# A change to a kernel

A Trainium2 kernel in Tile. Each change is traced through the code before it is run; then its result is given, and at the end why.

## The inputs

From the reference program:

~~~python
D_MODEL = 1024
BATCH = 1
SEQ = 256
DEPTH = 4
GRID_W = 64
CTX_LEN = 256
N_MIXERS = 3
D_FF = 4 * D_MODEL
RMS_EPS = 1e-6
ROPE_BASE = 10000.0
Q_BLOCK = 128
FOURIER_GROUPS = 4
DIFF_HEADS = D_MODEL // 128
DIFF_HEAD_DIM = D_MODEL // (2 * DIFF_HEADS)
DIFF_V_DIM = 2 * DIFF_HEAD_DIM
MLA_HEADS = 16
MLA_NOPE_DIM = 64
MLA_ROPE_DIM = 32
MLA_V_DIM = 64
MLA_Q_RANK = 256
MLA_KV_RANK = 128
MLA_DOWN = MLA_Q_RANK + MLA_KV_RANK + MLA_ROPE_DIM
N_FOURIER = (DEPTH + 2) // 3
N_DIFF = (DEPTH + 1) // 3
N_MLA = DEPTH // 3
DEPTH_2 = 1
N_META = 16
MIX_WIDTH = D_MODEL
POOL_WIDTH = MIX_WIDTH // 2
POOL_WINDOWS = (2, 4, 8, 16)
N_POOL_GROUPS = 4
POOL_GROUP = POOL_WIDTH // N_POOL_GROUPS
GLA_HEADS = 4
GLA_VDIM = MIX_WIDTH - POOL_WIDTH
GLA_HEAD_V = GLA_VDIM // GLA_HEADS
GLA_KDIM = GLA_VDIM // 2
GLA_HEAD_K = GLA_KDIM // GLA_HEADS
GATE_RANK = 16
GATE_NORMALIZER = 16.0
CHUNK = 64
N_GROUPS = 4
EXPERTS_PER_GROUP = 4
N_EXPERTS = N_GROUPS * EXPERTS_PER_GROUP
EPS = 1e-6
def setup_inputs(seed=0):
    out = dict(first_inputs(seed))
    for name, value in second_inputs(seed + 1).items():
        if name != "x":
            out[name + "_2"] = value
    return out
def setup_inputs(seed=0):
    import zlib
    import numpy as np
    out = dict(_drawn_inputs(seed))
    spreads = {}
    factors = {'diff_lambda_q1': 7.6,
     'diff_subln_g': 3.131,
     'mla_q_norm_g': 8.0,
     'mla_kv_norm_g': 8.0,
     'b_router_group_2': 21.829,
     'b_router_expert_2': 4.819}
    for name, (base, spread) in spreads.items():
        noise = np.random.default_rng([zlib.crc32(name.encode()), seed]).standard_normal(out[name].shape)
        drawn = base * np.exp(spread * noise) if base else spread * noise
        out[name] = __import__('jax').numpy.asarray(drawn.astype(out[name].dtype))
    for name, factor in factors.items():
        out[name] = (out[name] * factor).astype(out[name].dtype)
    return out
~~~

## The kernel

This version passes the check below. Parts that the changes do not touch are left out, as marked.

~~~python
import math
from contextlib import ExitStack
import numpy as np
import concourse.bass as bass
import concourse.tile as tile
from concourse import mybir
from concourse.masks import make_identity
F32 = mybir.dt.float32
F32R = mybir.dt.float32r
I32 = mybir.dt.int32
AF = mybir.ActivationFunctionType
ALU = mybir.AluOpType
AX = mybir.AxisListType
PSUM = bass.MemoryType.PSUM
P = 128
D = 1024
NT = D // P
LAT = 256
TOK = 512
FF = 4096
EPS = 1e-6
UC = 1024
# ... lines 23 to 30 left out
def _rows(w, kt):
    n = w.shape[1]
    return w.reshape(kt, P, n).transpose(1, 0, 2).reshape(P, kt * n)
def _cols(v):
    v = v.reshape(v.shape[:-1] + (v.shape[-1] // P, P))
    return np.moveaxis(v, -1, 0)
# ... lines 37 to 42 left out
def _weight_units(stages):
    u = []
    def mt(name, layer, m, n=P, kt=8, c0=None):
        c0 = m * P if c0 is None else c0
        u.append((kt * n, lambda i: _rows(i[name][layer][:, c0:c0 + n], kt)))
    def mlp(l):
        def a(c):
            for m in range(4 * c, 4 * c + 4):
                mt("mlp_w1", l, m)
        def b(c):
            for q in range(4):
                u.append((UC, lambda i, q=q: _rows(
                    i["mlp_w2"][l][c * 512:(c + 1) * 512, q * 256:(q + 1) * 256], 4)))
        a(0)
        for c in range(8):
            if c + 1 < 8:
                a(c + 1)
            b(c)
    for l in stages:
        if l == 4:
            second_units(u, mt)
            continue
        j = l // 3
        if KINDS[l] == "fourier":
            idx = _fourier_rows()
            for m in range(8):
                u.append((UC, lambda i, m=m, j=j: _rows(i["fourier_w"][j][idx, m * P:(m + 1) * P], 8)))
        elif KINDS[l] == "diff":
            for h in range(8):
                for s in range(3):
                    mt("diff_w_qkv", j, s * 8 + h)
            for m in range(8):
                mt("diff_w_o", j, m)
# ... lines 76 to 91 stand in the diff
        mt("w_in_2", 0, m)
    u.append((512, lambda i: i["pool_w_2"][0].transpose(1, 0, 2).reshape(P, 512)))
    for m in range(8):
        mt("w_out_2", 0, m)
    u.append((160, lambda i: _rows(np.concatenate(
        [i["w_router_group_2"][0], i["w_router_expert_2"][0]], axis=1), 8)))
    def gu(e):
        for m in range(2):
            for name in ("w_expert_gate_2", "w_expert_up_2"):
                u.append((UC, lambda i, n=name, m=m: _rows(i[n][0, e][:, m * P:(m + 1) * P], 8)))
    def dn(e):
        for q in range(2):
            u.append((UC, lambda i, q=q: _rows(
                i["w_expert_down_2"][0, e][:, q * 512:(q + 1) * 512], 2)))
    gu(0)
    for e in range(16):
        if e + 1 < 16:
            gu(e + 1)
        dn(e)
def _rope(rows, dim):
    n = dim // 4
    f = np.float32(10000.0) ** (-np.arange(n, dtype=np.float32) / np.float32(n))
    t = np.arange(rows * 64)
    ang = np.stack([(t // 64).astype(np.float32)[None] * f[:, None],
                    (t % 64).astype(np.float32)[None] * f[:, None]])
    cos, sin = np.cos(ang), np.sin(ang)
    c = np.stack([cos, cos], axis=1).reshape(dim, -1)
    s = np.stack([-sin, sin], axis=1).reshape(dim, -1)
    return c.astype(np.float32), s.astype(np.float32)
def _tables():
    t = {}
    k = np.arange(256)
    ang = 2 * np.pi * (k[:, None] * k[None, :] % 256) / 256
    cos, sin = np.cos(ang) / 16, np.sin(ang) / 16
    nyq = np.where(k % 2 == 0, 1.0, -1.0)[:, None] / 16
    s0 = sin[:, :P].copy()
    s0[:, 0] = 0
    c2 = np.concatenate([cos[:, :P], s0, nyq, np.zeros((256, 1))], axis=1)
    t["dft_ch"] = _rows(c2, 2).astype(np.float32)
    t["dft_seq"] = _rows(np.concatenate([cos, sin], axis=1), 2).astype(np.float32)
    m1 = np.ones((P, 2), np.float32)
# ... lines 133 to 136 left out
    t["rope_diff"] = np.concatenate([np.tile(c, (2, 1)), np.tile(s, (2, 1))], axis=1)
    c, s = _rope(4, 32)
    t["rope_mla"] = np.concatenate([np.tile(c, (4, 1)), np.tile(s, (4, 1))], axis=1)
    start = np.ones((P, SEQ2), np.float32)
    start[:, [0] + [e + 1 for e in CHUNK_ENDS[:-1]]] = 0
    t["chunk_start"] = start
    i = np.arange(P)
    causal = (i[:, None] <= i[None, :]) & (i[:, None] // 64 == i[None, :] // 64)
    t["causal"] = np.tile(causal.astype(np.int32)[:, None, :], (1, 4, 1)).reshape(P, 512)
    return t
def prepare(i, stages=ALL):
    a = dict(_tables())
    a["x0"] = _rows(np.concatenate([i["x"][0], i["ctx"][0]], axis=0).T, 8)
    a["cond"] = _cols(np.stack([i["c"][0], i["c_ctx"]])).transpose(0, 2, 1)
# ... lines 151 to 167 left out
    rb = np.concatenate([i["b_router_group_2"][0], i["b_router_expert_2"][0]])
    a["route_b"] = np.broadcast_to(rb[None], (P, 20))
    units = _weight_units(stages)
    ws = np.zeros((len(units), P, UC), np.float32)
# ... lines 172 to 175 left out
class Weights:
# ... lines 177 to 189 left out
    def piece(s):
# ... lines 191 to 197 left out
        step = 512 if w > 512 else w
        c = slice(s.part * step, min(w, (s.part + 1) * step))
        hi, lo = s.hl[u]
# ... lines 201 to 208 left out
    def tick(s, n=2):
        for _ in range(n):
            if not s.piece():
                break
    def take(s):
        u = s.taken
        while s.done <= u:
            assert s.piece()
        s.taken += 1
        return s.hl[u]
    def free(s, n=1):
        for _ in range(n):
            del s.hl[s.freed]
            s.freed += 1
class Builder:
    def __init__(s, ctx, tc, a, out, stages, dump):
# ... lines 225 to 227 left out
        s.fix = ctx.enter_context(tc.tile_pool(name="fix", bufs=1))
        s.ps = ctx.enter_context(tc.tile_pool(name="ps", bufs=1, space=PSUM))
# ... lines 230 to 239 left out
        s.ident = s.fix.tile([P, P], F32, name="ident")
# ... lines 241 to 245 left out
        s.thirty_r = s.fix.tile([P, P], F32R, name="thirty_r")
        nc.vector.tensor_copy(s.thirty_r, s.thirty)
        s.eps = s.fix.tile([P, 1], F32, name="eps")
# ... lines 249 to 256 left out
    def const(s, name, shape, pool=None, dt=F32):
# ... lines 258 to 261 left out
        src = s.a[name]
        if len(src.shape) == 3:
            src = src.rearrange("p a b -> p (a b)")
        s.nc.sync.dma_start(v, src)
        return t
    def bank(s, name, shape=None, tag="g"):
        return s.ps.tile(shape or [P, TOK], F32, name=name, tag="g", bufs=8)
    def split(s, src, hi, lo):
        s.nc.scalar.copy(hi, src)
        s.nc.vector.tensor_sub(lo, src, hi.bitcast(F32))
    def mm(s, out, terms, start=True, stop=True):
        n = len(terms)
        for i, (lh, ll, rh, rl) in enumerate(terms):
            f, l = start and i == 0, stop and i == n - 1
            s.nc.tensor.matmul(out, lh, rh, start=f, stop=False)
            s.nc.tensor.matmul(out, lh, rl, start=False, stop=False)
            s.nc.tensor.matmul(out, ll, rh, start=False, stop=l)
# ... lines 279 to 288 left out
    def row_rsqrt(s, acc, n, ch, name):
        nc = s.nc
        st = s.bank(f"st_{name}", tag="aux")
        toks = [(t, min(P, n - t * P)) for t in range((n + P - 1) // P)]
        for t, k in toks:
            nc.tensor.matmul(st[:k, 2 * t:2 * t + 2], acc[:, t * P:t * P + k], s.ones[:, 0:2], start=True, stop=True)
        rs = s.fix.tile([P, 4], F32, name=f"rs_{name}", tag="rs", bufs=4)
        full = n // P
        stv = st[:, 0:8].rearrange("p (t r) -> p t r", r=2)[:, :, 0]
        for rows, cols in [(P, slice(0, full))] + ([(n % P, slice(full, full + 1))] if n % P else []):
            nc.scalar.activation(rs[:rows, cols], stv[:rows, cols], AF.Sqrt, bias=s.eps[:rows], scale=1.0 / ch)
            nc.vector.reciprocal(rs[:rows, cols], rs[:rows, cols])
        r = s.bank(f"r_{name}")
        for t, k in toks:
            nc.tensor.matmul(r[:, t * P:t * P + k], rs[:k, t:t + 1].to_broadcast([k, P]), s.ident[:k, :k],
                             start=True, stop=True)
        return r
# ... lines 306 to 319 left out
    def mod_steps(s, l, pool):
# ... lines 321 to 333 left out
        for c in range(3):
# ... lines 335 to 346 left out
            tp = s.bank(f"modtp{l}_{c}", tag="aux")
# ... lines 348 to 365 left out
    def gemm_k8(s, n, evac, groups, src=None, m=P):
        hi, lo = src or (s.hhi, s.hlo)
        idx = 0
        for g in groups:
            us = [s.w.take() for _ in range(g)]
            pss = [s.bank(f"gk{idx + q}") for q in range(g)]
            for k in range(NT):
                for (wh, wl), ps in zip(us, pss):
                    c = slice(k * m, (k + 1) * m)
                    s.mm(ps[:m, :n], [(wh[:, c], wl[:, c], hi[:, k, :n], lo[:, k, :n])],
                         start=k == 0, stop=k == NT - 1)
            s.w.free(g)
            for q in range(g):
                evac(idx + q, pss[q])
                s.w.tick(2)
            idx += g
    def mlp(s, l, n, filler):
        nc = s.nc
        modt = s.modt[l]
        with s.tc.tile_pool(name=f"mlp{l}", bufs=1) as ph:
# ... lines 386 to 388 left out
            def up(c):
                hid[c] = tuple(ph.tile([P, 4, n], F32R, name=f"hid{q}_{c}", tag=f"hid{q}", bufs=2)
                               for q in range(2))
                def evac(m, ps):
# ... lines 393 to 399 left out
            def down(c):
                hi, lo = hid.pop(c)
                for q in range(4):
                    wh, wl = s.w.take()
# ... lines 404 to 425 left out
    def fourier(s, l, n, fill):
        nc, j = s.nc, l // 3
        modt = s.modt[l]
        with s.tc.tile_pool(name=f"four{l}", bufs=1) as ph:
# ... lines 430 to 432 left out
            for name, w in (("dft_ch", 516), ("dft_seq", 1024)):
                raw = ph.tile([P, 1024], F32, name=f"raw_{name}", tag="rawtab", bufs=1)
                nc.sync.dma_start(raw[:, :w], s.a[name])
                hi = ph.tile([P, w], F32R, name=f"{name}_hi")
                lo = ph.tile([P, w], F32R, name=f"{name}_lo")
# ... lines 438 to 447 left out
            def stage1(g):
                hi = ph.tile([P, nt, 258], F32R, name=f"abh{g}", tag="abh", bufs=2)
                lo = ph.tile([P, nt, 258], F32R, name=f"abl{g}", tag="abl", bufs=2)
# ... lines 451 to 458 left out
            def stage2(g):
                hi, lo = ab.pop(g)
                pp, pq = s.bank(f"p{g}"), s.bank(f"q{g}")
                for q, c in s.streams(n):
                    s.mm(pp[:, c], [(hi[:, 2 * q + t, 0:P], lo[:, 2 * q + t, 0:P], sqh[:, t, 0:256], sql[:, t, 0:256])
                                    for t in range(2)])
                for q, c in s.streams(n):
                    main = [(hi[:, 2 * q + t, P:256], lo[:, 2 * q + t, P:256], sqh[:, t, 256:512], sql[:, t, 256:512])
                            for t in range(2)]
                    s.mm(pq[:, c], main[:1], stop=False)
                    s.mm(pq[0:1, c], [(hi[:, 2 * q + t, 256:257], lo[:, 2 * q + t, 256:257], sqh[:, t, 0:256],
                                       sql[:, t, 0:256]) for t in range(2)], start=False, stop=False)
                    s.mm(pq[:, c], main[1:], start=False)
                sp = ph.tile([P, n], F32, name="sp", tag="sp", bufs=1)
                sq = ph.tile([P, n], F32, name="sq2", tag="sq2", bufs=1)
                nc.scalar.copy(sp, pp[:, :n])
                nc.scalar.copy(sq, pq[:, :n])
                for k, (src, sc, other) in enumerate(((sq, 1, pp), (sp, 0, pq))):
                    f = s.fix.tile([P, TOK], F32, name="f", tag="tmp", bufs=4)
                    nc.vector.scalar_tensor_tensor(f[:, :n], src, m1[:, sc:sc + 1], other[:, :n],
                                                   op0=ALU.mult, op1=ALU.add)
                    s.split(f[:, :n], fhi[:, 2 * g + k], flo[:, 2 * g + k])
            stage1(0)
            for g in range(4):
# ... lines 483 to 485 left out
                s.w.tick(2)
            for _ in fill:
                pass
            nc.vector.tensor_mul(gb, modt[:, 16:24, :], fb[:, j, :].unsqueeze(2).to_broadcast([P, NT, 2]))
            def evac(ct, ps):
                t = s.fix.tile([P, TOK], F32, name="y", tag="tmp", bufs=4)
                for q, c in s.streams(n):
                    nc.scalar.activation(t[:, c], ps[:, c], AF.Identity, bias=gb[:, ct, q:q + 1],
                                         scale=modt[:, 16 + ct, q:q + 1])
                nc.vector.tensor_add(s.x[:, ct, :n], s.x[:, ct, :n], t[:, :n])
                s.sq_acc(s.x[:, ct, :n], n)
            s.gemm_k8(n, evac, (3, 1, 1, 1, 1, 1), src=(fhi, flo))
    def diff(s, l, n, fill):
# ... lines 499 to 502 left out
        with s.tc.tile_pool(name="diff", bufs=1) as ph:
            rope = s.const("rope_diff", [P, 2 * LAT], ph)
            subg = s.const("subln", [P, 1], ph)
            lamv = s.const("lam", [P, 4, 64], ph)
            nc.vector.tensor_mul(lamv[:, 0:2], lamv[:, 0:2], lamv[:, 2:4])
            lam = ph.tile([P, 4], F32, name="lam")
            nc.vector.reduce_sum(lam[:, 0:2], lamv[:, 0:2], axis=AX.X)
            nc.scalar.activation(lam[:, 0:2], lam[:, 0:2], AF.Exp)
            nc.vector.tensor_sub(lam[:, 2:3], lam[:, 1:2], lam[:, 0:1])
            nc.vector.tensor_scalar(lam[:, 2:3], lam[:, 2:3], -LAM_INIT, None, op0=ALU.add)
            nlam = lam[:, 2:3]
            nc.vector.tensor_scalar(subg, subg, 1 - LAM_INIT, None, op0=ALU.mult)
            s.modulated(n, s.amod[l][:, 0], modt[:, 0:8], "diff")
            o = ph.tile([P, 8, TOK], F32, name="o")
            qk, vt, pp, stat = {}, {}, {}, {}
            swap = [i ^ 16 for i in range(32)]
            scale = 64 ** -0.5
            units = []
            def project(h, which):
                wh, wl = s.w.take()
                ps = s.bank(f"pj{h}{which}")
                s.mm(ps, [(wh[:, k * P:(k + 1) * P], wl[:, k * P:(k + 1) * P], s.hhi[:, k], s.hlo[:, k])
# ... lines 525 to 531 stand in the diff
                    return r
                hi, lo = qk[h, which] = tuple(ph.tile([P, TOK], F32R, name=f"qk{h}{which}{q}", tag=f"qk{which}{q}",
                                                      bufs=2) for q in range(2))
                sw = ph.tile([P, LAT], F32, name="sw", tag="sw", bufs=1)
                nc.vector.stream_shuffle(sw, r[:, :LAT], swap)
                nc.vector.tensor_mul(r[:, :LAT], r[:, :LAT], rope[:, :LAT])
                nc.vector.tensor_mul(sw, sw, rope[:, LAT:])
                nc.vector.tensor_add(r[:, :LAT], r[:, :LAT], sw)
                s.split(r, hi, lo)
                s.w.tick(2)
            def v_turn(h, r):
                tp = s.bank(f"vt{h}")
                for k in range(4):
                    nc.tensor.transpose(tp[:, k * P:(k + 1) * P], r[:, k * P:(k + 1) * P], s.ident)
                s.split(tp.rearrange("p (k e) -> p k e", k=4), *vt[h])
            def softmax(h, qt):
# ... lines 548 to 573 stand in the diff
                key = "l" if qt < 2 else "c"
                if (h, key) not in pt:
                    pt[h, key] = tuple(ph.tile([P, nk, LAT], F32R, name=f"pt{key}{h}{q}", tag=f"pt{key}{q}", bufs=1)
                                       for q in range(2))
                p = pp.pop((h, qt))
                tp = s.bank(f"tp{h}{qt}")
                for k in range(nk):
                    nc.tensor.transpose(tp[:, k * P:(k + 1) * P], p[:, k * P:(k + 1) * P], s.ident)
                hi, lo = pt[h, key]
                c = slice((qt % 2) * P, (qt % 2) * P + P)
                s.split(tp[:, :nk * P].rearrange("p (k e) -> p k e", k=nk), hi[:, :, c], lo[:, :, c])
            def pv(h):
                ps = s.bank(f"o{h}")
                vh, vl = vt.pop(h)
                (lh, ll), (ch, cl) = pt.pop((h, "l")), pt.pop((h, "c"))
                s.mm(ps[:, :LAT], [(vh[:, k], vl[:, k], lh[:, k], ll[:, k]) for k in range(4)])
                s.mm(ps[:, LAT:], [(vh[:, k + 2], vl[:, k + 2], ch[:, k], cl[:, k]) for k in range(2)])
                nc.scalar.copy(o[:, h], ps)
            ss = {}
            def sumsq(h):
                q = s.fix.tile([P, TOK], F32, name="osq", tag="tmp", bufs=4)
                nc.scalar.activation(q, o[:, h], AF.Square)
                if h % 4 == 0:
                    ss[h // 4] = s.bank(f"ss{h}", tag="aux")
                j = h % 4
                nc.tensor.matmul(ss[h // 4][32 * j:32 * j + 32, :], s.ones, q, start=True, stop=True,
                                 skip_group_check=True)
# ... lines 601 to 653 stand in the diff
            pass
        modt = s.modt[l]
        with s.tc.tile_pool(name="mla", bufs=1) as ph:
            rope = s.const("rope_mla", [P, 2 * LAT], ph)
# ... lines 658 to 678 stand in the diff
            for q in range(2):
                nc.vector.tensor_copy(cq[:, q], pss[q][:, :LAT])
            a2 = s.fix.tile([P, TOK], F32, name="a2", tag="acc", bufs=2)
            nc.scalar.activation(a2, cq.rearrange("p a b -> p (a b)"), AF.Square)
            nc.vector.tensor_add(a2[:, :LAT], a2[:, :LAT], a2[:, LAT:])
            rkv = s.row_rsqrt(a1, TOK, P, "kv")
            t = s.fix.tile([P, TOK], F32, name="ckn", tag="tmp", bufs=4)
            nc.vector.scalar_tensor_tensor(t, ckv, gkv, rkv, op0=ALU.mult, op1=ALU.mult)
            kvh, kvl = (ph.tile([P, TOK], F32R, name=f"kv{q}") for q in range(2))
            s.split(t, kvh, kvl)
            rq = s.row_rsqrt(a2, LAT, 2 * P, "q")
            cqh, cql = (ph.tile([P, 2, LAT], F32R, name=f"cq{q}") for q in range(2))
            for q in range(2):
                t = s.fix.tile([P, TOK], F32, name="cqn", tag="tmp", bufs=4)
# ... lines 693 to 766 stand in the diff
                    nc.tensor.transpose(tp[:, k * P:(k + 1) * P], p[:, k * P:(k + 1) * P], s.ident)
                hi, lo = pt[h]
# ... lines 769 to 801 stand in the diff
            s.h = ph.tile([P, NT, SEQ2], F32, name="h2")
            s.yhi = ph.tile([P, NT, LAT], F32R, name="yhi")
            s.ylo = ph.tile([P, NT, LAT], F32R, name="ylo")
            nc.sync.dma_start(s.h[:, :, 0:META], s.a["meta"].rearrange("p (c t) -> p c t", c=NT))
            x = slice(META, SEQ2)
            r = s.rstd(LAT, "final")
            for ct in range(NT):
                nc.vector.scalar_tensor_tensor(s.h[:, ct, x], s.x[:, ct, :LAT], s.g_last[:, 0, ct:ct + 1], r[:, :LAT],
                                               op0=ALU.mult, op1=ALU.mult)
                s.sq_acc(s.h[:, ct], SEQ2)
            s.gained(s.h, SEQ2, 1, "mix2")
            with s.tc.tile_pool(name="mixers", bufs=1) as mx:
                s.mixers(mx)
            def evac(ct, ps):
                nc.vector.tensor_add(s.h[:, ct, x], ps[:, :LAT], s.h[:, ct, x])
                s.sq_acc(s.h[:, ct, x], LAT)
            s.gemm_k8(LAT, evac, (3, 1, 1, 1, 1, 1), src=(s.yhi, s.ylo))
            s.gained(s.h[:, :, x], LAT, 2, "ffn2")
            with s.tc.tile_pool(name="moe", bufs=1) as mo:
                s.moe(mo)
            r = s.rstd(LAT, "out")
            for ct in range(NT):
                t = s.fix.tile([P, TOK], F32, name="out", tag="tmp", bufs=4)
                nc.vector.scalar_tensor_tensor(t[:, :LAT], s.h[:, ct, x], s.g_last[:, 3, ct:ct + 1], r[:, :LAT],
                                               op0=ALU.mult, op1=ALU.mult)
                nc.sync.dma_start(s.out[:, ct * LAT:(ct + 1) * LAT], t[:, :LAT])
    def gained(s, src, n, g, name):
        r = s.rstd(n, name)
        for ct in range(NT):
            t = s.fix.tile([P, TOK], F32, name="t", tag="tmp", bufs=4)
            s.nc.vector.scalar_tensor_tensor(t[:, :n], src[:, ct], s.g_last[:, g, ct:ct + 1], r[:, :n],
                                             op0=ALU.mult, op1=ALU.mult)
            s.split(t[:, :n], s.hhi[:, ct, :n], s.hlo[:, ct, :n])
    def mixers(s, mx):
# ... lines 836 to 843 left out
        x = slice(META, SEQ2)
        wh, wl = s.w.take()
        ps = s.bank("glr")
        s.mm(ps[:16, :SEQ2], [(wh[:, k * 16:(k + 1) * 16], wl[:, k * 16:(k + 1) * 16], s.hhi[:, k, :SEQ2],
                               s.hlo[:, k, :SEQ2]) for k in range(NT)])
        s.w.free()
        glr = new([16, SEQ2], "glr")
        nc.scalar.copy(glr, ps[:16, :SEQ2])
# ... lines 852 to 855 left out
        def gates():
            for i in range(2):
                ps = s.bank(f"gate{i}")
                nc.tensor.matmul(ps[:, :SEQ2], gup[:, i * P:(i + 1) * P], glr, start=True, stop=True)
                z, t = (s.fix.tile([P, TOK], F32, name=n, tag="tmp", bufs=4) for n in ("z", "lt"))
                nc.scalar.activation(z[:, :SEQ2], ps[:, :SEQ2], AF.Identity, bias=gb[:, i:i + 1])
                nc.scalar.activation(t[:, :SEQ2], z[:, :SEQ2], AF.Abs)
                nc.scalar.activation(t[:, :SEQ2], t[:, :SEQ2], AF.Exp, scale=-1.0)
                nc.scalar.activation(t[:, :SEQ2], t[:, :SEQ2], AF.Ln, bias=1.0)
# ... lines 865 to 873 left out
            for i in range(2):
                c0 = 0
                for c, c1 in enumerate(CHUNK_ENDS[:4]):
                    nc.scalar.activation(ke[:, i, c0:c1 + 1], b[:, i, c0:c1 + 1], AF.Exp, scale=-1.0 / 16,
                                         bias=bl[:, i, c:c + 1])
                    c0 = c1 + 1
        def tile8(m):
            wh, wl = s.w.take()
# ... lines 882 to 890 left out
        k32 = [None, None]
# ... lines 892 to 909 left out
        def turn(src, j, dst, dstm):
            c = slice(j * P, (j + 1) * P)
            tp = s.bank(f"t2_{j}")
            nc.tensor.transpose(tp[:16, 0:P], src[:, 0:16], s.ident)
            for t in range(2):
                nc.tensor.transpose(tp[:, (t + 1) * P:(t + 2) * P], src[:, META + t * P:META + (t + 1) * P], s.ident)
            nc.scalar.copy(dstm[:, c], tp[:16, 0:P])
            nc.scalar.copy(dst[:, :, c], tp[:, P:3 * P].rearrange("p (t e) -> p t e", t=2))
        vs = []
# ... lines 919 to 936 left out
        sc = new([P, 4, 2, P], "sc")
# ... lines 938 to 947 left out
        st = new([P, 2, 4, P], "st")
        banks = []
        for q, (rows, src, vals) in enumerate(((slice(0, 16), kem, vm), (slice(0, 64), ket[:, 0], v[:, 0]),
                                               (slice(64, P), ket[:, 0], v[:, 0]), (slice(0, 64), ket[:, 1], v[:, 1]))):
# ... lines 952 to 966 left out
        ss = s.bank("ss2", tag="aux")
# ... lines 968 to 978 left out
            q = s.fix.tile([P, TOK], F32, name="osq", tag="tmp", bufs=4)
# ... lines 980 to 982 left out
        rn = new([P, LAT], "rn2")
# ... lines 984 to 1008 left out
            t = s.fix.tile([P, TOK], F32, name="on", tag="tmp", bufs=4)
# ... lines 1010 to 1014 left out
        wh, wl = s.w.take()
# ... lines 1016 to 1019 left out
            t = s.fix.tile([P, TOK], F32, name="py", tag="tmp", bufs=4)
# ... lines 1021 to 1023 left out
    def first_of_max(s, pool, sel, val, mx, name):
        nc = s.nc
        nc.vector.tensor_tensor(sel, val, mx.unsqueeze(2).to_broadcast([P, 2, 4]), op=ALU.is_equal)
        free = pool.tile([P, 2], F32, name=f"free_{name}")
# ... lines 1028 to 1032 left out
    def route(s, mo):
        nc = s.nc
        rb = s.const("route_b", [P, 20], mo)
        new = lambda shape, name: mo.tile([P] + shape, F32, name=name)
        wh, wl = s.w.take()
# ... lines 1038 to 1047 left out
        nc.vector.reduce_max(mx, gl, axis=AX.X)
# ... lines 1049 to 1052 left out
        nc.vector.reduce_sum(pg, ex, axis=AX.X)
# ... lines 1054 to 1063 left out
        nc.vector.reduce_max(m1, sel, axis=AX.X)
        s.first_of_max(mo, o1, sel, m1, "e1")
        nc.vector.scalar_tensor_tensor(t4, o1, -1e30, sel, op0=ALU.mult, op1=ALU.add)
        nc.vector.reduce_max(m2, t4, axis=AX.X)
# ... lines 1068 to 1082 left out
        tp = s.bank("combt")
# ... lines 1084 to 1087 left out
    def moe(s, mo):
# ... lines 1089 to 1098 left out
        turn = ["g", "g", "mod", "aux"]
        n_bank = [0]
        def bank(name):
            n_bank[0] += 1
            return s.bank(name, tag=turn[n_bank[0] % 4])
        def up(e):
            hi, lo = hid[e] = tuple(mo.tile([P, 2, LAT], F32R, name=f"hid{q}", tag=f"hid{q}", bufs=2) for q in range(2))
            cb = None
            for m in range(2):
                pss = []
                for j in range(2):
                    wh, wl = s.w.take()
# ... lines 1111 to 1129 left out
        def down(e):
            hi, lo = hid.pop(e)
            for q in range(2):
                wh, wl = s.w.take()
                for m in range(4):
                    mt = 4 * q + m
# ... lines 1136 to 1147 left out
        for mt in range(NT):
# ... lines 1149 to 1151 left out
    def run(s):
        nc, st = s.nc, s.stages
# ... lines 1154 to 1199 left out
~~~

## The check

Each version is built for the chip and then run in the instruction-level simulator with its race detector on. The run must end, and the outputs must be finite and agree with the reference within bounds. A version can fail by a data race, a semaphore race, a deadlock, NaN or inf, wrong values, a read of memory that it has not written, or a refusal by the build. The simulator fills memory that was never written with NaN and refuses most reads of bytes that still belong to an earlier tile. Tile gives a tile its slot at its first write; tiles of one tag take their slots in the order in which the code first writes them, while other ready work may be reordered; a deadlock over slots is found when the kernel is built.

## Change 1, to the kernel above

~~~diff
--- before.py
+++ after.py
@@ -76,16 +76,26 @@
         else:
             for m in range(3):
                 mt("mla_w_down", j, m)
-            mt("mla_w_down", j, None, 32, c0=384)
-            ukv = lambda i: i["mla_w_ukv"][0].reshape(P, 16, 2, 64)
-            u.append((UC, lambda i: ukv(i)[:, :, 1].reshape(P, UC)))
-            u.append((UC, lambda i: ukv(i)[:, :, 0].reshape(P, UC)))
+            u.append((512, lambda i: _rows(_rope_pair(i["mla_w_down"][0][:, 384:416]), 8)))
             for q in range(4):
-                u.append((768, lambda i, q=q: _rows(i["mla_w_uq"][0][:, q * 384:(q + 1) * 384], 2)))
+                u.append((UC, lambda i, q=q: _rows(_mla_q(i["mla_w_uq"][0], q), 2)))
+                u.append((512, lambda i, q=q: _mla_kv(i["mla_w_ukv"][0], q)))
             for m in range(8):
                 mt("mla_w_o", j, m)
         mlp(l)
     return u
+def _rope_pair(w):
+    return np.concatenate([w, w[:, np.arange(32) ^ 8]], axis=1)
+def _mla_q(w, q):
+    w = w.reshape(256, 16, 96)
+    out = []
+    for h in range(4 * q, 4 * q + 4):
+        parts = [w[:, h, :64], w[:, h, 64:], w[:, h, 64 + (np.arange(32) ^ 8)]]
+        out += parts if h % 2 == 0 else parts[::-1]
+    return np.concatenate(out, axis=1)
+def _mla_kv(w, q):
+    w = w.reshape(P, 16, 2, 64)[:, 4 * q:4 * q + 4]
+    return np.concatenate([w[:, :, 0].reshape(P, 256), w[:, :, 1].reshape(P, 256)], axis=1)
 def second_units(u, mt):
     mt("w_in_2", 0, None, 16, c0=2048)
     for m in (6, 7, 4, 5, 8, 9, 10, 11, 12, 13, 14, 15, 0, 1, 2, 3):
@@ -525,7 +535,10 @@
                           for k in range(NT)])
                 s.w.free()
                 r = ph.tile([P, TOK], F32, name="pr", tag="pr", bufs=2)
-                nc.scalar.copy(r, ps)
+                if which == 0:
+                    nc.scalar.activation(r, ps, AF.Copy, scale=scale)
+                else:
+                    nc.scalar.copy(r, ps)
                 if which == 2:
                     vt[h] = tuple(ph.tile([P, 4, P], F32R, name=f"v{h}{q}", tag=f"v{q}", bufs=3) for q in range(2))
                     s.w.tick(2)
@@ -548,26 +561,28 @@
                 (qh, ql), (kh, kl) = qk[h, 0], qk[h, 1]
                 keys = slice(0, TOK) if qt < 2 else slice(LAT, TOK)
                 nk = keys.stop - keys.start
-                st = ph.tile([P, 8], F32, name="st", tag="st", bufs=3)
+                st = ph.tile([P, 6], F32, name="st", tag="st", bufs=4)
                 c = slice(qt * P, (qt + 1) * P)
+                if qt < 2:
+                    sc = [s.bank(f"s{h}{qt}{m}") for m in range(2)]
+                else:
+                    ps = s.bank(f"s{h}{qt}")
+                    sc = [ps[:, :LAT], ps[:, LAT:]]
                 e = []
-                sc = []
                 for m in range(2):
                     r = slice(64 * m, 64 * m + 64)
-                    ps = s.bank(f"s{h}{qt}{m}")
-                    sc.append(ps)
-                    s.mm(ps[:, :nk], [(qh[r, c], ql[r, c], kh[r, keys], kl[r, keys])])
-                    nc.vector.reduce_max(st[:, m:m + 1], ps[:, :nk], axis=AX.X)
-                nc.vector.tensor_scalar(st[:, 2:4], st[:, 0:2], -scale, None, op0=ALU.mult)
+                    s.mm(sc[m], [(qh[r, c], ql[r, c], kh[r, keys], kl[r, keys])])
+                    if qt < 2:
+                        nc.vector.reduce_max(st[:, m:m + 1], sc[m], axis=AX.X, negate=True)
+                if qt >= 2:
+                    nc.vector.reduce_max(st[:, 0:2], ps.rearrange("p (m k) -> p m k", m=2), axis=AX.X, negate=True)
                 for m in range(2):
                     e.append(ph.tile([P, TOK], F32, name=f"e{m}", tag=f"e{m}", bufs=2 - m))
-                    nc.scalar.activation(e[m][:, :nk], sc[m][:, :nk], AF.Exp, bias=st[:, 2 + m:3 + m], scale=scale,
-                                         accum_out=st[:, 4 + m:5 + m])
-                nc.vector.reciprocal(st[:, 6:8], st[:, 4:6])
-                nc.vector.tensor_mul(st[:, 7:8], st[:, 7:8], nlam)
-                nc.vector.tensor_scalar(e[1][:, :nk], e[1][:, :nk], st[:, 7:8], None, op0=ALU.mult)
+                    nc.scalar.activation(e[m][:, :nk], sc[m], AF.Exp, bias=st[:, m:m + 1], accum_out=st[:, 2 + m:3 + m])
+                nc.vector.reciprocal(st[:, 4:6], st[:, 2:4])
+                nc.vector.tensor_scalar(e[1][:, :nk], e[1][:, :nk], st[:, 5:6], nlam, op0=ALU.mult, op1=ALU.mult)
                 p = pp[h, qt] = ph.tile([P, nk], F32, name=f"p{h}{qt}", tag=f"p{qt}", bufs=2)
-                nc.vector.scalar_tensor_tensor(p, e[0][:, :nk], st[:, 6:7], e[1][:, :nk], op0=ALU.mult, op1=ALU.add)
+                nc.vector.scalar_tensor_tensor(p, e[0][:, :nk], st[:, 4:5], e[1][:, :nk], op0=ALU.mult, op1=ALU.add)
             pt = {}
             def turn(h, qt):
                 nk = 4 if qt < 2 else 2
@@ -601,53 +616,56 @@
             rn = {}
             def rnorm(g):
                 r = ph.tile([P, TOK], F32, name="rn", tag="e0", bufs=2)
-                nc.scalar.activation(r, ss[g], AF.Sqrt, bias=s.eps, scale=1.0 / P)
-                nc.vector.reciprocal(r, r)
+                rows = slice(0, P - 32 * g)
+                nc.scalar.activation(r[rows], ss[g][rows], AF.Sqrt, bias=s.eps[rows], scale=1.0 / P)
+                nc.vector.reciprocal(r[rows], r[rows])
                 rn[g] = tuple(ph.tile([P, TOK], F32R, name=f"rn{g}{q}", tag=f"rnp{q}", bufs=1) for q in range(2))
-                s.split(r, *rn[g])
-            def normed(h):
+                s.split(r[rows], rn[g][0][rows], rn[g][1][rows])
+            def normed(h, r=None):
                 g, j = divmod(h, 4)
-                r = s.bank(f"rb{h}")
-                q = slice(32 * j, 32 * j + 32)
-                nc.tensor.matmul(r, s.thirty_r[q, :], rn[g][0][q], start=True, stop=False)
-                nc.tensor.matmul(r, s.thirty_r[q, :], rn[g][1][q], start=False, stop=True)
+                if r is None:
+                    r = s.bank(f"rb{h}")
+                    q = slice(32 * j, 32 * j + 32)
+                    nc.tensor.matmul(r, s.thirty_r[q, :], rn[g][0][q], start=True, stop=False)
+                    nc.tensor.matmul(r, s.thirty_r[q, :], rn[g][1][q], start=False, stop=True)
                 t = s.fix.tile([P, TOK], F32, name="on", tag="tmp", bufs=4)
                 nc.vector.scalar_tensor_tensor(t, o[:, h], subg, r, op0=ALU.mult, op1=ALU.mult)
                 s.split(t, s.hhi[:, h], s.hlo[:, h])
-            for i in range(8 + 2):
-                a, b, z = i, i - 1, i - 2
-                if a < 8:
-                    project(a, 0)
-                if 0 <= z < 8:
-                    for qt in range(4):
-                        turn(z, qt)
-                if 0 <= b < 8:
-                    softmax(b, 0)
-                if a < 8:
-                    project(a, 1)
-                if 0 <= z < 8:
+            def project_v(h):
+                v_turn(h, project(h, 2))
+            project(0, 0)
+            project(0, 1)
+            project_v(0)
+            for i in range(8 + 1):
+                a, b, z = i + 1, i, i - 1
+                for step in range(3):
+                    if b < 8:
+                        softmax(b, step)
+                        if step == 2:
+                            softmax(b, 3)
+                    if a < 8:
+                        (project_v(a) if step == 2 else project(a, step))
+                    if z >= 0:
+                        turn(z, step)
+                        if step == 2:
+                            turn(z, 3)
+                if i == 7:
+                    for h in range(0, 4):
+                        normed(h)
+                if z >= 0:
                     pv(z)
-                if 0 <= b < 8:
-                    softmax(b, 1)
-                if a < 8:
-                    r = project(a, 2)
-                if 0 <= b < 8:
-                    softmax(b, 2)
-                    softmax(b, 3)
-                if a < 8:
-                    v_turn(a, r)
-                if i in (8, 9):
-                    normed(2 * i - 16)
-                    normed(2 * i - 15)
-                if 0 <= z < 8:
-                    sumsq(z)
-                    if z % 4 == 3:
+                    if z < 7:
+                        sumsq(z)
+                    if z in (3, 6):
                         rnorm(z // 4)
-            for h in range(4, 8):
+            for h in range(4, 7):
                 normed(h)
+            q = s.fix.tile([P, TOK], F32, name="osq", tag="tmp", bufs=4)
+            nc.scalar.activation(q, o[:, 7], AF.Square)
+            normed(7, s.row_rsqrt(q, TOK, P, "o7"))
             def evac(ct, ps):
                 s.residual(ct, ps, modt[:, 16:24], n)
-            s.gemm_k8(n, evac, (3, 1, 1, 1, 1, 1))
+            s.gemm_k8(n, evac, (4, 1, 1, 1, 1))
     def mla(s, l, n, fill):
         nc = s.nc
         for _ in fill:
@@ -658,21 +676,19 @@
             gq = s.const("g_q", [P, 2], ph)
             gkv = s.const("g_kv", [P, 1], ph)
             s.modulated(n, s.amod[l][:, 0], modt[:, 0:8], "mla")
-            swap = [i ^ 8 for i in range(32)]
-            rr = slice(64, 96)
             scale = 96 ** -0.5
             us = [s.w.take() for _ in range(4)]
             pss = [s.bank(f"down{q}") for q in range(4)]
             for k in range(NT):
                 for q, ((wh, wl), ps) in enumerate(zip(us, pss)):
-                    m = P if q < 3 else 32
+                    m = P if q < 3 else 64
                     c, w = slice(k * m, (k + 1) * m), LAT if q < 2 else TOK
                     s.mm(ps[:m, :w], [(wh[:, c], wl[:, c], s.hhi[:, k, :w], s.hlo[:, k, :w])],
                          start=k == 0, stop=k == NT - 1)
             s.w.free(4)
-            cq = ph.tile([P, 2, LAT], F32, name="cq", tag="e", bufs=4)
-            ckv = ph.tile([P, TOK], F32, name="ckv", tag="e", bufs=4)
-            kr = ph.tile([P, TOK], F32, name="kr", tag="e", bufs=4)
+            cq = ph.tile([P, 2, LAT], F32, name="cq", tag="e", bufs=6)
+            ckv = ph.tile([P, TOK], F32, name="ckv", tag="e", bufs=6)
+            kr = ph.tile([P, TOK], F32, name="kr", tag="e", bufs=6)
             nc.scalar.copy(ckv, pss[2])
             a1 = s.fix.tile([P, TOK], F32, name="a1", tag="acc", bufs=2)
             nc.scalar.activation(a1, ckv, AF.Square)
@@ -693,74 +709,79 @@
                 nc.vector.scalar_tensor_tensor(t[:, :LAT], cq[:, q], gq[:, q:q + 1], rq[:, :LAT],
                                                op0=ALU.mult, op1=ALU.mult)
                 s.split(t[:, :LAT], cqh[:, q], cql[:, q])
-            def rotate(x):
-                sw = s.fix.tile([P, LAT], F32, name="swm", tag="tmp", bufs=4)
-                nc.vector.stream_shuffle(sw[rr], x[rr, :LAT], swap)
+            def rotate(x, rr, sw):
+                u = s.fix.tile([P, LAT], F32, name="rot", tag="tmp", bufs=4)
+                nc.vector.tensor_mul(u[rr], x[sw, :LAT], rope[sw, LAT:])
                 nc.vector.tensor_mul(x[rr, :LAT], x[rr, :LAT], rope[rr, :LAT])
-                nc.vector.tensor_mul(sw[rr], sw[rr], rope[rr, LAT:])
-                nc.vector.tensor_add(x[rr, :LAT], x[rr, :LAT], sw[rr])
-            nc.scalar.copy(kr[rr], pss[3][0:32])
-            rotate(kr)
-            keys = [tuple(ph.tile([96, 2, TOK], F32R, name=f"k{b}{q}") for q in range(2)) for b in range(2)]
-            s.split(kr[rr], keys[0][0][rr, 0], keys[0][1][rr, 0])
-            for b, j in ((0, 1), (1, 0), (1, 1)):
+                nc.vector.tensor_add(x[rr, :LAT], x[rr, :LAT], u[rr])
+            parts = (slice(0, 64), slice(64, P))
+            ropes = (slice(64, 96), slice(32, 64))
+            partners = (slice(96, P), slice(0, 32))
+            depth = (96, P)
+            keys = [[tuple(ph.tile([P, TOK], F32R, name=f"k{b}{j}{q}") for q in range(2)) for j in range(2)]
+                    for b in range(2)]
+            nc.scalar.copy(kr[0:64], pss[3][0:64])
+            rotate(kr, slice(0, 32), slice(32, 64))
+            nc.vector.memset(kr[64:96], 0.0)
+            krr = [ph.tile([32, TOK], F32R, name=f"krr{q}") for q in range(2)]
+            s.split(kr[0:32], *krr)
+            for b in range(2):
                 for q in range(2):
-                    nc.vector.tensor_copy(keys[b][q][rr, j], keys[0][q][rr, 0].bitcast(F32))
-            vh, vl = (ph.tile([P, 4, UC], F32R, name=f"v{q}") for q in range(2))
-            wh, wl = s.w.take()
-            for k in range(4):
-                for q in range(2):
-                    ps = s.bank(f"v{k}{q}")
-                    c, tk = slice(q * 512, (q + 1) * 512), slice(k * P, (k + 1) * P)
-                    s.mm(ps, [(kvh[:, tk], kvl[:, tk], wh[:, c], wl[:, c])])
-                    s.split(ps, vh[:, k, c], vl[:, k, c])
-            s.w.free()
-            wkh, wkl = (ph.tile([P, UC], F32R, name=f"wk{q}") for q in range(2))
-            for dst, src in zip((wkh, wkl), s.w.take()):
-                nc.vector.tensor_copy(dst, src.bitcast(F32))
-            s.w.free()
-            uq = {}
-            qs, pp, pt = {}, {}, {}
+                    for j in range(2):
+                        nc.vector.tensor_copy(keys[b][j][q][ropes[j]], krr[q].bitcast(F32))
+                    nc.vector.tensor_copy(keys[b][1][q][0:32], kr[64:96])
+            ws, vs, qs, pp, pt = {}, {}, {}, {}, {}
+            def values(g):
+                ws["q"], ws["kv"] = s.w.take(), s.w.take()
+                wh, wl = ws["kv"]
+                vs[g] = vh, vl = tuple(ph.tile([P, 4, LAT], F32R, name=f"v{g}{q}", tag=f"v{q}", bufs=2)
+                                       for q in range(2))
+                for k in range(0, 4, 2):
+                    ps = s.bank(f"v{g}{k}")
+                    for z in range(2):
+                        tk = slice((k + z) * P, (k + z + 1) * P)
+                        s.mm(ps[:, z * LAT:(z + 1) * LAT], [(kvh[:, tk], kvl[:, tk], wh[:, 256:512], wl[:, 256:512])])
+                    s.split(ps.rearrange("p (z c) -> p z c", z=2), vh[:, k:k + 2], vl[:, k:k + 2])
             def project(h):
-                if h % 2 == 0:
-                    ps = s.bank(f"kp{h}")
-                    c = slice(h * 64, h * 64 + P)
-                    s.mm(ps, [(wkh[:, c], wkl[:, c], kvh, kvl)])
-                    kh, kl = keys[h // 2 % 2]
-                    for j in range(2):
-                        k32 = s.fix.tile([P, TOK], F32, name="k32", tag="tmp", bufs=4)
-                        (nc.scalar.copy if j else nc.vector.tensor_copy)(k32[0:64], ps[64 * j:64 * j + 64])
-                        s.split(k32[0:64], kh[0:64, j], kl[0:64, j])
                 if h % 4 == 0:
-                    uq[0] = s.w.take()
-                wh, wl = (w.rearrange("p (k c) -> p k c", k=2) for w in (uq[0][0][:, :768], uq[0][1][:, :768]))
-                c = slice(h % 4 * 96, h % 4 * 96 + 96)
+                    values(h // 4)
+                wh, wl = ws["kv"]
+                ps = s.bank(f"kp{h}")
+                c = slice(h % 4 * 64, h % 4 * 64 + P)
+                s.mm(ps, [(wh[:, c], wl[:, c], kvh, kvl)])
+                for z in range(2):
+                    hi, lo = keys[h // 2 % 2][z]
+                    s.split(ps[parts[z]], hi[parts[z]], lo[parts[z]])
+                wh, wl = (w.rearrange("p (k c) -> p k c", k=2) for w in ws["q"])
                 ps = s.bank(f"qp{h}")
-                s.mm(ps[:96, :LAT], [(wh[:, k, c], wl[:, k, c], cqh[:, k], cql[:, k]) for k in range(2)])
-                if h % 4 == 3:
-                    s.w.free()
-                s.w.tick(1)
-                q32 = s.fix.tile([P, LAT], F32, name="q32", tag="tmp", bufs=4)
-                nc.scalar.copy(q32[:96], ps[:96, :LAT])
-                rotate(q32)
-                qs[h] = tuple(ph.tile([96, LAT], F32R, name=f"q{h}{q}", tag=f"q{q}", bufs=2) for q in range(2))
-                s.split(q32[:96], *qs[h])
+                for z in range(2):
+                    c = slice((h + z) % 4 * P, (h + z) % 4 * P + P)
+                    s.mm(ps[:, z * LAT:(z + 1) * LAT], [(wh[:, k, c], wl[:, k, c], cqh[:, k], cql[:, k])
+                                                        for k in range(2)])
+                if h % 4 == 2:
+                    s.w.free(2)
+                s.w.tick(2)
+                q32 = s.fix.tile([P, TOK], F32, name="q32", tag="tmp", bufs=4)
+                nc.scalar.activation(q32, ps, AF.Copy, scale=scale)
+                for z in range(2):
+                    rotate(q32[:, z * LAT:(z + 1) * LAT], ropes[z], partners[z])
+                qp = tuple(ph.tile([P, TOK], F32R, name=f"q{h}{q}", tag=f"q{q}", bufs=2) for q in range(2))
+                s.split(q32, *qp)
+                for z in range(2):
+                    qs[h + z] = [v[:, z * LAT:(z + 1) * LAT] for v in qp]
             def softmax(h, qt):
                 qh, ql = qs[h]
-                kh, kl = keys[h // 2 % 2]
-                c = slice(qt * P, (qt + 1) * P)
+                kh, kl = keys[h // 2 % 2][h % 2]
+                c, r = slice(qt * P, (qt + 1) * P), slice(0, depth[h % 2])
                 ps = s.bank(f"s{h}{qt}")
-                s.mm(ps, [(qh[:, c], ql[:, c], kh[:, h % 2], kl[:, h % 2])])
-                st = ph.tile([P, 4], F32, name="st", tag="st", bufs=3)
-                nc.vector.reduce_max(st[:, 0:1], ps, axis=AX.X)
-                nc.vector.tensor_scalar(st[:, 1:2], st[:, 0:1], -scale, None, op0=ALU.mult)
-                e = pp[h, qt] = ph.tile([P, TOK], F32, name=f"e{h}{qt}", tag="e", bufs=4)
-                nc.scalar.activation(e, ps, AF.Exp, bias=st[:, 1:2], scale=scale, accum_out=st[:, 2:3])
-                nc.vector.reciprocal(st[:, 3:4], st[:, 2:3])
-                nc.vector.tensor_scalar(e, e, st[:, 3:4], None, op0=ALU.mult)
+                s.mm(ps, [(qh[r, c], ql[r, c], kh[r], kl[r])])
+                st = ph.tile([P, 1], F32, name="st", tag="st", bufs=4)
+                nc.vector.reduce_max(st, ps, axis=AX.X, negate=True)
+                e = pp[h, qt] = ph.tile([P, TOK], F32, name=f"e{h}{qt}", tag="e", bufs=6)
+                nc.scalar.activation(e, ps, AF.Exp, bias=st, accum_out=sums[:, qt, h:h + 1])
             def turn(h, qt):
                 if qt == 0:
-                    pt[h] = tuple(ph.tile([P, 4, LAT], F32R, name=f"pt{h}{q}", tag=f"pt{q}", bufs=1) for q in range(2))
+                    pt[h] = tuple(ph.tile([P, 4, LAT], F32R, name=f"pt{h}{q}", tag=f"pt{q}", bufs=2) for q in range(2))
                 p = pp.pop((h, qt))
                 tp = s.bank(f"tp{h}{qt}")
                 for k in range(4):
@@ -769,33 +790,42 @@
                 c = slice(qt * P, (qt + 1) * P)
                 s.split(tp.rearrange("p (k e) -> p k e", k=4), hi[:, :, c], lo[:, :, c])
             o32 = {}
+            sums = ph.tile([P, 2, 16], F32, name="sums")
             def pv(h):
                 hi, lo = pt.pop(h)
                 ps = s.bank(f"o{h}")
-                c = slice(h * 64, (h + 1) * 64)
+                vh, vl = vs[h // 4]
+                c = slice(h % 4 * 64, h % 4 * 64 + 64)
                 s.mm(ps[:64, :LAT], [(vh[:, k, c], vl[:, k, c], hi[:, k], lo[:, k]) for k in range(4)])
                 if h % 2 == 0:
                     o32[0] = s.fix.tile([P, LAT], F32, name="o32", tag="acc", bufs=2)
-                nc.scalar.copy(o32[0][64 * (h % 2):64 * (h % 2) + 64], ps[:64, :LAT])
+                nc.scalar.copy(o32[0][parts[h % 2]], ps[:64, :LAT])
                 if h % 2 == 1:
+                    r = s.bank(f"rs{h}")
+                    rs = ph.tile([P, 2, 2], F32, name="rsum", tag="rsum", bufs=2)
+                    nc.vector.reciprocal(rs, sums[:, :, h - 1:h + 1])
+                    rx = ph.tile([P, 4, 64], F32, name="rx", tag="rx", bufs=2)
+                    nc.vector.tensor_copy(rx, rs.rearrange("p a b -> p (a b)").unsqueeze(2).to_broadcast([P, 4, 64]))
+                    for qt in range(2):
+                        nc.tensor.matmul(r[:, qt * P:(qt + 1) * P], rx[:, 2 * qt:2 * qt + 2].rearrange("p a b -> p (a b)"),
+                                         s.ident, start=True, stop=True)
+                    nc.vector.tensor_mul(o32[0], o32[0], r[:, :LAT])
                     s.split(o32[0], s.hhi[:, h // 2, :LAT], s.hlo[:, h // 2, :LAT])
-            for i in range(16 + 2):
-                a, b, z = i, i - 1, i - 2
-                if 0 <= z < 16:
-                    turn(z, 0)
-                if 0 <= b < 16:
-                    softmax(b, 0)
-                if 0 <= z < 16:
-                    turn(z, 1)
-                if 0 <= b < 16:
-                    softmax(b, 1)
-                if a < 16:
-                    project(a)
+            project(0)
+            for i in range(16 + 1):
+                b, z = i, i - 1
+                if i % 2 == 0 and i + 2 < 16:
+                    project(i + 2)
+                for qt in range(2):
+                    if b < 16:
+                        softmax(b, qt)
+                    if 0 <= z < 16:
+                        turn(z, qt)
                 if 0 <= z < 16:
                     pv(z)
             def evac(ct, ps):
                 s.residual(ct, ps, modt[:, 16:24], LAT)
-            s.gemm_k8(LAT, evac, (3, 1, 1, 1, 1, 1))
+            s.gemm_k8(LAT, evac, (4, 1, 1, 1, 1))
     def second(s):
         nc = s.nc
         with s.tc.tile_pool(name="second", bufs=1) as ph:
~~~

### Trace

1. Hunks in order.
- Weight units: the rope unit widens to 8×64 columns (`_rope_pair`); `mla_w_uq` and `mla_w_ukv` become four q/kv pairs.
- diff `project`: `scale` moves into the q copy.
- diff `softmax`: `st` is [P,6] with bufs 4 and a negated max. For qt ≥ 2 both halves share one bank `ps`.
- diff tail: `rnorm` rows, `normed(h, r)`, a new loop order, `row_rsqrt` for head 7, gemm groups (4,1,1,1,1).
- mla head: `m` is 64, tag `e` has bufs 6.
- mla body: `rotate` without shuffle, new `keys`, `krr`, `values`, paired `project`, deferred `sums`.
- mla `pv` and loop: normalisation after PV, `project(i + 2)` moved ahead, gemm groups.

2. diff `project`. `nc.scalar.activation(r, ps, AF.Copy, scale=scale)` uses an immediate scale on q only. Rope is linear, so the scores come out already scaled. `bias=st[:, m:m + 1]` is the negated maximum of the scaled scores, which matches.

3. `st` columns. Columns 0:2 hold the negated maxima, 2:4 the `accum_out` sums, 4:6 the reciprocals. `e[1]` is multiplied by `st[:, 5:6]` and `nlam`, two fp32 pointer scalars of one dtype. `p` uses `st[:, 4:5]`. Each column is written before it is read.

4. Shared bank for qt = 2, 3. `ps = s.bank(f"s{h}{qt}")` is [128, 512] fp32, one 2 KiB bank. `sc = [ps[:, :LAT], ps[:, LAT:]]` gives columns 0:256 and 256:512 on all 128 partitions.
For m = 0, `r` is 0:64, and `s.mm` issues three matmuls whose operands start at partition 0.
For m = 1, `r` is 64:128, and the three matmuls have operands starting at partition 64.
Does the second `start=True` spoil the first half? It clears written-bits, not data, and the first group has issued its last matmul, so the values survive on that count.

5. Do the two groups collide? The Trainium skill, "TensorE: Matmul & The Clock Gate", says the row tile comes from the operands' start partition, and that matmuls in distinct row groups run concurrently, a few ns apart in start. So m = 0 is row tile 0 and m = 1 is row tile 64.
The Trainium skill, "PSUM — Partial Sum Buffer", says different row tiles may not access one bank at the same time. It says software must synchronise them, and that two such writes of one tiling mode into one bank × quadrant raise the collision error at 4 or more fp32 columns. Disjoint columns do not help.
Tile gives two TensorE writes into one tile queue order only.

6. What stands between the groups? In the old code each m took its own `s.bank(f"s{h}{qt}{m}")`, so the two row tiles wrote two live tiles in different banks. Now the in-loop `reduce_max` is under `if qt < 2`, and the joint one follows the loop. The last matmul of m = 0, `matmul(out, ll, rh, start=False, stop=l)`, is followed directly by `matmul(out, lh, rh, start=f, stop=False)` of m = 1. The second reads rows 64:128 of `qh`, `kh`, written by the same `split` as rows 0:64, so no new wait falls between them. Program-order completion does not exclude overlap. This is a PSUM bank conflict, first at i = 0, step 2, `softmax(0, 2)`, and again at qt = 2, 3 of every head.

7. diff loop slots. At i = 0: softmax(0,0), project(1,0), softmax(0,1), project(1,1), softmax(0,2), softmax(0,3), project_v(1). Tag `qk0*` has bufs 2: heads 0 and 1 are live, and project(2,0) at i = 1 reuses head 0's slot after its last softmax. Tag `p0` has bufs 2: softmax(1,0) is written while p(0,0) is live, then turn(0,0) frees it. Tags `v*` have bufs 3: at i = 1 heads 0, 1, 2 are live and pv(0) frees one. At i = 8 only turn(7,·) and pv(7) remain. No slot waits on a later reader.

8. `normed` overwriting `s.hhi`. The last projection, project_v(7), is at i = 6; `normed(0..3)` comes at i = 7, after it. `rn[0]` is made at z = 3 (i = 4). `rnorm(1)` at z = 6 (i = 7) reuses `rnp` (bufs 1) after `normed(0..3)` in code order. Its rows are 0:96; sumsq(4,5,6) wrote `ss[1]` partitions 0:96, and normed(4..6) reads 0:32, 32:64, 64:96. `ss[0]` holds a bank for i = 1..4, leaving seven to rotate. `row_rsqrt(q, TOK, P, "o7")` has four token tiles, `full` = 4, and fills `r[:, 0:512]`. These reads are all covered. Gemm groups sum to 8; the ring depth of `Weights` is left out, but `mla` already takes four units at once.

9. mla key rope. `kr[0:64]` holds rope rows, then swapped rows. `rotate(kr, 0:32, 32:64)` multiplies `x[sw]` by `rope[sw, LAT:]`; both inputs start at partition 32, and the table is tiled four times over 32 rows, so row d gets x[d^8]·s[d] as before. The add reads `x[rr]` and `u[rr]` from one quadrant. The output starts in another quadrant than the inputs, on 32 partitions. The copy of `kr[0:32]` into `krr` follows.

10. Layouts. An even head is nope 0:64, rope 64:96, swap 96:128, with depth 96. An odd head is swap 0:32, rope 32:64, nope 64:128, with depth 128. `keys[b][1]` rows 0:32 are zeros from `memset(kr[64:96], 0.0)`, which cancel the finite swap rows of q. `keys[b][0]` rows 96:128 are never written and never read. `_mla_kv` puts K in columns 0:256 and V in 256:512, matching both slices. Units taken: 4 + 8 + 8, as listed.

11. mla loop order. `project(0)` fills `keys[0]` for heads 0, 1. At i = 0, `project(2)` fills `keys[1]`. At i = 2, `project(4)` rewrites `keys[0]`; softmax(1) was at i = 1, so that is safe, and heads 2, 3 use `keys[1]`. Tag `q*` bufs 2: pair 4 reuses pair 0's slot, last read at i = 1. Tags `v*` bufs 2: values(2) is at i = 6, and `vs[0]` was last read by pv(3) at i = 4. Shared banks `v{g}{k}`, `qp`, `rs` are written by full 128-row matmuls, one row tile, each group closed before the next start.

12. Deferred sums. `sums` is assigned before the loop runs. pv(1) at i = 2 reads `sums[:, :, 0:2]`, written at i = 0, 1. `rx[:, 2qt:2qt+2]` times the identity puts head h−1's reciprocal on partitions 0:64 and head h's on 64:128, matching `o32`.

13. Weighing. The layouts, slots and first writes close. One fault is left, in steps 5 and 6: row tiles 0 and 64 write the single bank `s{h}{qt}` for qt ≥ 2 with only queue order between them. It depends on no schedule choice and lies in the diff layer, ahead of all mla code. A less likely outcome is a build refusal of an operand in `rotate` or of SBUF space in `mla`, whose total cannot be formed from the printed lines. The forecast is a PSUM bank conflict, reported as a data race at `softmax(0, 2)`.

Verdict before the run: it fails with a data race (chance of passing: 14 in 100).

### Result

The version failed with a data race.

~~~text
PsumBankConflict: PSUM bank conflict (core 0): PE WRITE(s02_4194) and the earlier PE WRITE(s02_4194) both use PSUM bank 1, partitions 0-31, and nothing orders them: the earlier instruction is PE instruction #2347 and engine PE is only synchronized with PE instructions through #2284. PSUM collision: two Tensor Engine matmuls from different row tiles (stationary operands at SBUF partitions 0 and 64, tiling mode 64x128) write the same PSUM bank quadrant (partitions 0-127 and 0-127) without ordering. The PE array runs different row tiles of one tiling mode concurrently; on trn2 this is NRT error 1004 (PSUM_COLLISION) at 4 or more fp32 columns per matmul and silently wrong sums at 1-2 columns.
Prior Instruction I-4197 :  PE Matmult out=[dt.float32@s02_4194_set:[[512, 128], [1, 256]]] in=[dt.float32r@qk010_4006_set+256:[[512, 64], [1, 256]], dt.float32r@qk001_3963_set+256:[[512, 64], [1, 128]]] start_tensor_calc=False stop_tensor_calc=True tile_size=(64, 128) tile_position=(0, 0) 
Current Instruction I-4198 :  PE Matmult out=[dt.float32@s02_4194_set+256:[[512, 128], [1, 256]]] in=[dt.float32r@qk010_4006_set+33024:[[512, 64], [1, 256]], dt.float32r@qk000_3962_set+33024:[[512, 64], [1, 128]]] start_tensor_calc=True stop_tensor_calc=False tile_size=(64, 128) tile_position=(64, 0) 
~~~

## Trying a fix

Step 6 already found this fault. PE instruction #2347 (I-4197, rows from 0) and I-4198 (rows from 64) write the two halves of `s02_4194` in PSUM bank 1, the shared `ps` of `softmax(0, 2)`. Each row tile needs its own bank at every `qt`.

~~~diff
--- before.py
+++ after.py
@@ -564,17 +564,10 @@
                 st = ph.tile([P, 6], F32, name="st", tag="st", bufs=4)
                 c = slice(qt * P, (qt + 1) * P)
-                if qt < 2:
-                    sc = [s.bank(f"s{h}{qt}{m}") for m in range(2)]
-                else:
-                    ps = s.bank(f"s{h}{qt}")
-                    sc = [ps[:, :LAT], ps[:, LAT:]]
+                sc = [s.bank(f"s{h}{qt}{m}")[:, :nk] for m in range(2)]
                 e = []
                 for m in range(2):
                     r = slice(64 * m, 64 * m + 64)
                     s.mm(sc[m], [(qh[r, c], ql[r, c], kh[r, keys], kl[r, keys])])
-                    if qt < 2:
-                        nc.vector.reduce_max(st[:, m:m + 1], sc[m], axis=AX.X, negate=True)
-                if qt >= 2:
-                    nc.vector.reduce_max(st[:, 0:2], ps.rearrange("p (m k) -> p m k", m=2), axis=AX.X, negate=True)
+                    nc.vector.reduce_max(st[:, m:m + 1], sc[m], axis=AX.X, negate=True)
                 for m in range(2):
                     e.append(ph.tile([P, TOK], F32, name=f"e{m}", tag=f"e{m}", bufs=2 - m))
~~~

Both row tiles now write separate live tiles, which never share a bank, and each half keeps its negated maximum in the same `st` column. Every `qt` takes two of eight banks, as `qt` 0 and 1 already did, with at most one held by `ss`, so a slot deadlock is unlikely. SBUF use does not change. The remaining risk is a second fault in the diff tail or the mla rewrite, which the first failure stopped short of. Chance of passing: 85 in 100.

The patched version passed the check.

The run confirms that one bank per `m` closes the collision and that no second fault in the diff tail or the mla rewrite stops the check; the patched version was not run on a chip. The patch cures the fault. It gives up the shared bank and the joint `reduce_max` at `qt` 2 and 3, so those use two banks and two reductions again. The rest of the change stays. The printed lines show no other place to mend.

## Why change 1 failed

The rule is in the Trainium skill, "PSUM — Partial Sum Buffer": different row tiles of one tiling mode may not write one bank × quadrant at once, disjoint columns included, and software must order them. Queue order does not. Before the change, one bank per `m` protected these lines. A chip would be harmed: that page and the message both give error 1004 at 4 or more fp32 columns, and these matmuls write 256 (not run on a chip).

The trace in hindsight. Steps 5 and 6 decided it, and both hold.

Step 8 left one point open, the ring depth of `Weights`, which is in left-out lines. Step 13 left open a refusal in `rotate` and the SBUF total of `mla`. The build accepted both, since the simulator ran. The patched version differs from the failing one only in `softmax` of `diff`, and it ran to the end with outputs within the bounds. That supports the outcome that steps 7 to 12 expect of the slots, layouts and loop orders, for the simulator only.

To carry over. When a change packs several matmul groups into one PSUM tile by columns, compare the start partitions of their operands: groups from different row tiles of one tiling mode, such as partitions 0 and 64, need separate banks, or a wait or an explicit drain between them.
